# A change to a kernel

A Trainium2 kernel in raw Bass. Each change is traced through the code before it is run; then its result is given, and at the end why.

## The inputs

From the reference program:

~~~python
D_MODEL = 1024
BATCH = 1
SEQ = 256
DEPTH = 2
ATTN_HEADS = 8
HEAD_DIM = 64
ATTN_WIDTH = ATTN_HEADS * HEAD_DIM
LRU_BLOCKS = 8
LRU_BLOCK_W = 64
LRU_WIDTH = LRU_BLOCKS * LRU_BLOCK_W
MIX_WIDTH = ATTN_WIDTH + LRU_WIDTH
IN_COLS = 3 * ATTN_WIDTH + 2 * LRU_WIDTH
DILATED_PAIRS = ((128, 1), (512, 4), (2048, 16))
Q_BLOCK = 128
ROT_DIM = HEAD_DIM // 4
ROPE_THETA = 500000.0
ATTN_SCALE = 1.0 / math.sqrt(HEAD_DIM)
NEG_INF = -1e30
CONV_W = 4
LRU_C = 8.0
D_FF = 3584
N_EXPERTS = 8
TOP_K = 2
N_DENSE = (DEPTH + 1) // 2
N_MOE = DEPTH // 2
RMS_EPS = 1e-6
kernel_name = "hymba_dilated_rglru_moe_trunk"
_drawn_inputs = setup_inputs
def setup_inputs(seed: int = 0) -> dict:
    key = jax.random.key(seed)
    ks = jax.random.split(key, 26)
    f32 = jnp.float32
    def nrm(k, shape, fan_in):
        return jax.random.normal(k, shape, f32) * (fan_in ** -0.5)
    def gain(k, shape):
        return 1.0 + 0.02 * jax.random.normal(k, shape, f32)
    x = jax.random.normal(ks[0], (BATCH, SEQ, D_MODEL), f32)
    offset = jax.random.randint(ks[1], (BATCH, 1), 0, 4096, dtype=jnp.int32)
    positions = (offset + jnp.arange(SEQ, dtype=jnp.int32)[None, :]).astype(jnp.int32)
    u = jax.random.uniform(ks[2], (DEPTH, LRU_WIDTH), f32, 0.9, 0.999)
    a0 = u ** (1.0 / LRU_C)
    lru_lambda = jnp.log(a0) - jnp.log1p(-a0)
    return {
        "x": x,
        "positions": positions,
        "pre_mix_g": gain(ks[3], (DEPTH, D_MODEL)),
        "w_in": nrm(ks[4], (DEPTH, D_MODEL, IN_COLS), D_MODEL),
        "conv_w": nrm(ks[5], (DEPTH, CONV_W, LRU_WIDTH), CONV_W),
        "conv_b": 0.02 * jax.random.normal(ks[6], (DEPTH, LRU_WIDTH), f32),
        "w_rgate": nrm(ks[7], (DEPTH, LRU_BLOCKS, LRU_BLOCK_W, LRU_BLOCK_W), LRU_BLOCK_W),
        "b_rgate": 0.02 * jax.random.normal(ks[8], (DEPTH, LRU_WIDTH), f32),
        "w_igate": nrm(ks[9], (DEPTH, LRU_BLOCKS, LRU_BLOCK_W, LRU_BLOCK_W), LRU_BLOCK_W),
        "b_igate": 0.02 * jax.random.normal(ks[10], (DEPTH, LRU_WIDTH), f32),
        "lru_lambda": lru_lambda,
        "attn_out_g": gain(ks[11], (DEPTH, ATTN_WIDTH)),
        "lru_out_g": gain(ks[12], (DEPTH, LRU_WIDTH)),
        "w_out": nrm(ks[13], (DEPTH, MIX_WIDTH, D_MODEL), MIX_WIDTH),
        "post_mix_g": gain(ks[14], (DEPTH, D_MODEL)),
        "pre_ffn_g": gain(ks[15], (DEPTH, D_MODEL)),
        "post_ffn_g": gain(ks[16], (DEPTH, D_MODEL)),
        "dense_w_gate": nrm(ks[17], (N_DENSE, D_MODEL, D_FF), D_MODEL),
        "dense_w_up": nrm(ks[18], (N_DENSE, D_MODEL, D_FF), D_MODEL),
        "dense_w_down": nrm(ks[19], (N_DENSE, D_FF, D_MODEL), D_FF),
        "router_w": nrm(ks[20], (N_MOE, D_MODEL, N_EXPERTS), D_MODEL),
        "moe_w_gate": nrm(ks[21], (N_MOE, N_EXPERTS, D_MODEL, D_FF), D_MODEL),
        "moe_w_up": nrm(ks[22], (N_MOE, N_EXPERTS, D_MODEL, D_FF), D_MODEL),
        "moe_w_down": nrm(ks[23], (N_MOE, N_EXPERTS, D_FF, D_MODEL), D_FF),
    }
def setup_inputs(seed=0):
    import zlib
    import numpy as np
    out = dict(_drawn_inputs(seed))
    spreads = {}
    factors = {'b_rgate': 8.0, 'b_igate': 8.0}
    for name, (base, spread) in spreads.items():
        noise = np.random.default_rng([zlib.crc32(name.encode()), seed]).standard_normal(out[name].shape)
        drawn = base * np.exp(spread * noise) if base else spread * noise
        out[name] = __import__('jax').numpy.asarray(drawn.astype(out[name].dtype))
    for name, factor in factors.items():
        out[name] = (out[name] * factor).astype(out[name].dtype)
    return out
~~~

## The kernel

This version passes the check below. Parts that the changes do not touch are left out, as marked.

~~~python
from contextlib import ExitStack
import math
import numpy as np
import concourse.bass as bass
from concourse import mybir
F32 = mybir.dt.float32
F32R = mybir.dt.float32r
I32 = mybir.dt.int32
ALU = mybir.AluOpType
ACT = mybir.ActivationFunctionType
AX_X = mybir.AxisListType.X
P = 128
T = 256
TT = T // P
D = 1024
DK = D // P
LAYERS = 2
HEADS, DH = 8, 64
AW = HEADS * DH
LW = 512
LJ = LW // P
# ... lines 22 to 25 left out
EXPERTS = 8
EPS = 1e-6
NEG = -1e30
SCALE = 1.0 / math.sqrt(DH)
# ... lines 30 to 32 left out
AHEAD = 7
# ... lines 34 to 39 left out
C = 128
# ... lines 41 to 63 left out
for _l in range(LAYERS):
# ... lines 65 to 67 left out
        PRE += [(kind, 0, c) for kind, c in DENSE_UNITS]
NPRE = len(PRE)
assert NEU % RING == 0 and (2 * NEU) % AHEAD == 0
# ... lines 71 to 77 stand in the diff
              ("row0", EXPERTS), ("row_gap", EXPERTS), ("last", EXPERTS)]
def columns(table):
    at, out = 0, {}
# ... lines 81 to 86 left out
def constants():
# ... lines 88 to 101 left out
    put("chunk0", (np.arange(NCAND) // EXPERTS + 1)[None, :] * C)
    put("nth", np.arange(NEXTRA)[None, :] + 1)
    put("cand_e", (np.arange(NCAND) % EXPERTS)[None, :])
    put("row0", (np.arange(EXPERTS) * C)[None, :])
    put("row_gap", ((EXPERTS - 3) * C - np.arange(EXPERTS) * C)[None, :])
    put("last", (np.arange(EXPERTS) == EXPERTS - 1)[None, :] * C)
    return c
# ... lines 109 to 115 stand in the diff
            return ctx.enter_context(nc.sbuf_tensor(name, shape, dt))
        def sem(name):
            return ctx.enter_context(nc.semaphore(name))
        ring = sb("ring", [P, RING, UCOLS])
        w_hi = sb("w_hi", [P, AHEAD, HCOLS], F32R)
        w_lo = sb("w_lo", [P, AHEAD, HCOLS], F32R)
        xs = sb("xs", [P, TT, D])
        hn = sb("hn", [P, TT, D])
        hT_both = sb("hT_both", [P, DK, 2, T], F32R)
        gain = sb("gain", [P, 2, D])
# ... lines 126 to 132 left out
        lru_g = sb("lru_g", [P, LJ, T])
# ... lines 134 to 136 left out
        ones = sb("ones", [P, P])
# ... lines 138 to 144 left out
        sp = sb("sp", [P, 4, LAYERS * LJ])
        negmax = sb("negmax", [P, 2, TT])
        den = sb("den", [P, HEADS, TT])
        rden = sb("rden", [P, HEADS, TT])
        ssq = sb("ssq", [P, 10 * LAYERS])
# ... lines 150 to 158 stand in the diff
        top = sb("top", [P, 6, TT])
        mask_te = sb("mask_te", [P, TT, EXPERTS])
        slot = sb("slot", [P, TT, EXPERTS])
        cnt = sb("cnt", [P, EXPERTS])
# ... lines 163 to 172 left out
        pair_gate = sb("pair_gate", [P, 2, TT])
        u_pad = sb("u_pad", [P, LJ, T + TAPS - 1])
        extra_f = sb("extra_f", [P, 1 + NEXTRA])
# ... lines 176 to 181 stand in the diff
        masked = flat(lru_d)[:, 0:6 * P].rearrange("p (a c) -> p a c", a=2)
        probs = flat(lru_g)[:, 0:6 * P].rearrange("p (a c) -> p a c", a=2)
        probsT = flat(lru_a)[:, 0:6 * P].rearrange("p (a c) -> p a c", a=2)
# ... lines 185 to 189 left out
        pick = flat(lru_g)[:, 0:TT * C].rearrange("p (t c) -> p t c", t=TT)
# ... lines 191 to 194 left out
        hT_hi, hT_lo = hT_both[:, :, 0, :], hT_both[:, :, 1, :]
# ... lines 196 to 199 left out
        ps = [psum[:, i, :] for i in range(8)]
# ... lines 201 to 203 left out
        def cc(name, a=None, b=None):
            lo, hi = CON[name]
            return con[:, lo + (a or 0):(lo + b) if b is not None else hi]
        def pc(name, i):
            lo, _ = PAR[name]
            return par[:, lo + i:lo + i + 1]
        ident = cc("ident")
# ... lines 211 to 225 left out
        hn_ready = sem("hn_ready")
# ... lines 227 to 241 left out
        sqrt_ready = sem("sqrt_ready")
        rec_ready = sem("rec_ready")
        rec2_ready = sem("rec2_ready")
# ... lines 245 to 251 stand in the diff
        v_evac = sem("v_evac")
        rot_ready = sem("rot_ready")
        qk_tr = sem("qk_tr")
# ... lines 255 to 257 left out
        masked_ready = sem("masked_ready")
        probs_ready = sem("probs_ready")
        probs_tr = sem("probs_tr")
        probsT_ready = sem("probsT_ready")
        pv_done = sem("pv_done")
        o_ready = sem("o_ready")
        on_ready = sem("on_ready")
        o_tr = sem("o_tr")
        mixA_hi = sem("mixA_hi")
        mixA_ready = sem("mixA_ready")
        tile0_done = sem("tile0_done")
# ... lines 269 to 283 left out
        slots_mm = sem("slots_mm")
        routed = sem("routed")
        pick_ready = sem("pick_ready")
# ... lines 287 to 315 left out
        def _(sync):
            sync.dma_start(xs[:, 0, :], x[0]).then_inc(x_loaded[0], 16)
            sync.dma_start(xs[:, 1, :], x[1]).then_inc(x_loaded[1], 16)
            sync.dma_start(gain[:, 0, :], gains[0:1].partition_broadcast(P)).then_inc(pre_gain_loaded, 16)
            sync.dma_start(con[:, :], consts).then_inc(consts_loaded, 16)
            sync.dma_start(par[:, :], params).then_inc(params_loaded, 16)
# ... lines 322 to 353 left out
                sync.wait_ge(out_ready, o + 1)
                sync.dma_start(out[tt][:, d], xs[:, tt, d]).then_inc(stored, 16)
# ... lines 356 to 377 stand in the diff
                        pool.tensor_tensor(rstd[:, r:r + 1], ms[:, r:r + 1], mhalf[:, :],
                                           ALU.pow).then_inc(rstd_ready, 1)
                    if (layer, which) == (0, PRE_FFN):
                        pool.memset(flat(lru_g), 0.0).then_inc(rows_zero, 1)
                    if (layer, which) == (1, PRE_FFN):
# ... lines 383 to 397 left out
        def _(pe):
# ... lines 399 to 404 left out
            def warm(n, bank):
                for _ in range(n):
                    pe.matmul(ps[bank], ones[:, :], ones[:, :].unsqueeze(1).to_broadcast([P, 4, P]),
                              start=True, stop=True)
# ... lines 409 to 412 left out
            def hT(k, a=0, b=T):
                return hT_hi[:, k, a:b], hT_lo[:, k, a:b]
            def norm_transposes(layer, which):
# ... lines 416 to 421 left out
                for tt in range(TT):
                    if n > 0 and tt == 1:
                        warm(1, 2)
                    for b, bank in enumerate(NORM_BANKS):
                        if b % 2 == 0:
                            pe.wait_ge(hn_ready, 2 * (TT * n + tt) + b // 2 + 1)
# ... lines 428 to 433 left out
            def norm_wait(layer, which, s):
                pe.wait_ge(hT_ready, 4 * (2 * layer + (which == PRE_FFN)) + 2 * (s + 1))
# ... lines 436 to 456 left out
            def last_rows(n, stationary):
                pe.wait_ge(lo_ready, 2 * n + 2)
                for tt in range(TT):
                    for s in range(2):
                        for half in range(2):
                            w = cols(half_at(2 * n + s), half * 512, 512, D)(0)
                            mm = product(ps[2 + 2 * tt + half], stationary(s, tt), w, start=False, stop=(s == 1))
                        if tt == TT - 1:
                            mm.then_inc(half_done, 1)
                    if tt == 0:
                        mm.then_inc(tile0_done, 1)
            def mixer(layer):
# ... lines 469 to 497 left out
                def values(n, at, s, tt):
                    if tt == 0:
                        pe.wait_ge(lo_ready, 2 * n + s + 1)
                    w = cols(half_at(2 * n + s), 0, FC, FC)
                    for k in range(4):
                        mm = product(ps[2 + tt][:, at * FC:(at + 1) * FC], hT(4 * s + k, tt * P, (tt + 1) * P), w(k),
                                     start=(s == 0 and k == 0), stop=(s == 1 and k == 3))
                    if tt == TT - 1:
                        mm.then_inc(half_done, 1)
# ... lines 507 to 517 left out
                pe.wait_ge(msR_ready, layer + 1)
                turn_heads(1, 6)
                def scores(h):
                    if h % 4 == 0:
                        pe.wait_ge(qkT_ready, 4 * layer + h // 2 + 2)
                    if h >= 2:
                        pe.wait_ge(masked_ready, HEADS * layer + h)
# ... lines 525 to 537 left out
                def turn(h):
                    pe.wait_ge(probs_ready, HEADS * layer + h + 1)
                    if h >= 1:
                        pe.wait_ge(probsT_ready, HEADS * layer + h)
                    for b in range(3):
                        mm = pe.transpose(ps[1][:, b * P:(b + 1) * P], probs[:, h % 2, b * P:(b + 1) * P], ident)
                    mm.then_inc(probs_tr, 1)
                def weigh(h):
                    pe.wait_ge(probsT_ready, HEADS * layer + h + 1)
# ... lines 547 to 556 left out
                def project(n, s, k, tiles=range(TT)):
                    if 0 in tiles:
                        pe.wait_ge(lo_ready, 2 * n + s + 1)
                    for tt in tiles:
# ... lines 561 to 569 stand in the diff
                    if p == LJ:
                        pe.wait_ge(masked_ready, HEADS * (layer + 1))
                    i = p % LJ
                    project(first + 10 + i // 2, i % 2, LJ + i, (p // LJ,))
                for h in range(HEADS + 2):
                    if h < HEADS and h % 2 == 0:
# ... lines 576 to 607 stand in the diff
                    n += PRE_AT[("gate", 0, 0)]
                    bank = 6 if kind == "up" else 0
                    if kind == "gate" and c >= 1:
# ... lines 611 to 646 left out
            for k in range(DK):
                if k % 4 == 0:
                    norm_wait(1, PRE_FFN, k // 4)
                mm = product(ps[4][0:EXPERTS, 0:T], (rw_hi[:, k, :], rw_lo[:, k, :]), hT(k),
# ... lines 651 to 653 left out
            for tt in range(TT):
                mm = pe.transpose(ps[5][:, tt * EXPERTS:(tt + 1) * EXPERTS],
                                  logitsT[0:EXPERTS, tt * P:(tt + 1) * P], ident[0:EXPERTS, 0:EXPERTS])
# ... lines 657 to 668 stand in the diff
                        mm = pe.matmul(ps[bank][:, k * C:(k + 1) * C],
                                       hn[:, tt, (4 * b + k) * P:(4 * b + k + 1) * P], pick[:, tt, :],
                                       start=(tt == 0), stop=(tt == TT - 1))
                mm.then_inc(gathered, 1)
            def turn_rows(b, bank):
                for k in range(4):
                    mm = pe.transpose(ps[bank][:, k * C:(k + 1) * C], rows_in[:, (4 * b + k) * P:(4 * b + k + 1) * P],
                                      ident)
                return mm
            warm(1, 6)
            pe.wait_ge(pick_ready, 1)
# ... lines 680 to 749 left out
        def _(act):
            act.dma_start(pos_i[:, :], positions).then_inc(pos_loaded, 16)
            def load_layer(layer):
                if layer == 0:
                    act.wait_ge(cleared, 2)
                else:
                    act.wait_ge(gates_mm, LJ * layer)
                for h in range(2):
# ... lines 758 to 763 stand in the diff
                              .partition_broadcast(P)).then_inc(gain_loaded, 16)
            def load_pre_gain(n):
                act.wait_ge(hn_ready, 2 * TT * n)
                act.dma_start(gain[:, 0, :], gains[n:n + 1].partition_broadcast(P)).then_inc(pre_gain_loaded, 16)
            split_next = [0]
            def split_hi(h, item=None):
                n = h // 2
                loaded, done = 16 * (n // RING + 1), h - AHEAD + 1
# ... lines 772 to 777 left out
                act.activation(w_hi[:, h % AHEAD, :], ring[:, n % RING, (h % 2) * HCOLS:(h % 2 + 1) * HCOLS],
                               ACT.Copy).then_inc(hi_ready, 1)
            def keep_up(units, halves=AHEAD):
                while split_next[0] < 2 * units + halves:
                    split_hi(split_next[0])
                    split_next[0] += 1
            def sumsq(r, rows):
                if r >= 1:
                    act.wait_ge(sumsq_ready, r)
                act.activation(junk[:, 0:rows.free_size()], rows, ACT.Square,
                               accum_out=ssq[:, r:r + 1]).then_inc(sumsq_ready, 1)
# ... lines 789 to 798 left out
            def norm_hi(layer, which):
                n = 2 * layer + (which == PRE_FFN)
                for b, bank in enumerate(NORM_BANKS):
# ... lines 802 to 804 left out
                    act.activation(hT_hi[:, 2 * b:2 * b + 2, :], ps[bank].rearrange("p (a t) -> p a t", a=2),
                                   ACT.Copy).then_inc(hT_hi_ready, 1)
            def small_functions():
                act.wait_ge(params_loaded, 16)
                a, b = PAR["router_w"]
                act.activation(rw_hi[:, :, :], par[:, a:b].rearrange("p (k e) -> p k e", k=DK),
                               ACT.Copy).then_inc(rw_hi_ready, 1)
# ... lines 812 to 814 left out
                act.activation(sp[:, 1, :], sp[:, 0, :], ACT.Exp, scale=-1.0).then_inc(explam_ready, 1)
            sumsq_x(0, PRE_MIX)
            def mixer(layer):
                first = PRE_AT[("in", layer, 0)]
                norm_hi(layer, PRE_MIX)
                keep_up(first)
# ... lines 821 to 827 stand in the diff
                                   ACT.Copy).then_inc(u_evac, 1)
                    keep_up(first + i + 1)
# ... lines 830 to 837 left out
                for j in range(LJ):
# ... lines 839 to 841 left out
                    act.activation(lru_b[:, j, :], bank[:, T:2 * T], ACT.Sigmoid,
                                   bias=pc("b_igate", layer * LJ + j)).then_inc(sigmoids, 1)
                act.wait_ge(sigmoids, LJ * (layer + 1))
                for j in range(LJ):
                    act.activation(lru_d[:, j, :], lru_a[:, j, :], ACT.Exp,
                                   scale=sp[:, 2, layer * LJ + j:layer * LJ + j + 1]).then_inc(decay_ready, 1)
                act.wait_ge(decay_ready, LJ * (layer + 1))
                for j in range(LJ):
                    act.activation(lru_a[:, j, :], lru_a[:, j, :], ACT.Tanh,
                                   scale=sp[:, 3, layer * LJ + j:layer * LJ + j + 1]).then_inc(tanh_ready, 1)
# ... lines 852 to 859 left out
                def heads_hi(half, bank):
                    act.wait_ge(qk_tr, 2 * layer + half + 1)
                    for hi, b in ((q_hi, bank), (k_hi, bank + 1)):
                        act.activation(hi[:, 2 * half:2 * half + 2, :], ps[b].rearrange("p (a t) -> p a t", a=2),
                                       ACT.Copy).then_inc(qkT_hi_ready, 1)
                def values_out(half):
                    act.wait_ge(half_done, 2 * (first + 9 + half))
                    d = slice(half * FC, (half + 1) * FC)
                    act.activation(v_at[:, :, d], psum[:, 2:4, d], ACT.Copy).then_inc(v_evac, 1)
                heads_hi(0, 0)
                values_out(0)
                heads_hi(1, 6)
                for h in range(HEADS):
                    act.wait_ge(masked_ready, HEADS * layer + h + 1)
                    for tt, c in enumerate((slice(0, P), slice(P, 3 * P))):
                        ins = act.activation(probs[:, h % 2, c], masked[:, h % 2, c], ACT.Exp, scale=-1.0,
                                             bias=negmax[:, h % 2, tt:tt + 1], accum_out=den[:, h, tt:tt + 1])
# ... lines 877 to 883 stand in the diff
                                                 scale=pc("lru_out_g", layer * LJ + j))
                        ins.then_inc(mixR_hi, 1)
                    if h == 3:
                        keep_up(first + 9)
                    if h == 4:
                        keep_up(first + 9, AHEAD + 1)
                    if h == 5:
                        keep_up(first + 10)
                for tt in range(TT):
# ... lines 893 to 906 stand in the diff
                sumsq(stat(layer, POST_MIX, 1), tokens_of(1))
                sumsq_x(layer, PRE_FFN)
                norm_hi(layer, PRE_FFN)
# ... lines 910 to 915 stand in the diff
            for n, (kind, c) in enumerate(DENSE_UNITS):
                if (kind, c) == ("gate", 2):
                    act.wait_ge(rows_zero, 1)
                    act.dma_start(x_rows.rearrange("(m c) d -> c m d", c=C),
                                  flat(lru_g).unsqueeze(1).to_broadcast([P, NITEM + 1, D])).then_inc(y_stored, 16)
                    act.dma_start(y_rows[(EXPERTS - 1) * C:, :].rearrange("(m c) d -> c m d", c=C),
                                  flat(lru_g).unsqueeze(1).to_broadcast([P, NEXTRA + 1, D])).then_inc(y_stored, 16)
                if kind == "gate":
# ... lines 924 to 926 left out
                    act.activation(gate_sum, psum[:, 0:2, T:2 * T], ACT.Copy).then_inc(gate_copied, 1)
                if kind == "up":
                    act.wait_ge(half_done, 2 * (n0 + n + 1))
                    act.activation(prod[:, c % 2, :].rearrange("p (f t) -> p f t", f=FPC), psum[:, 6:8, T:2 * T],
                                   ACT.Copy).then_inc(up_copied, 1)
# ... lines 932 to 937 left out
                if kind == "up":
                    act.wait_ge(prod_ready, c + 1)
                    act.activation(act_hi[:, FPC * (c % 2):FPC * (c % 2 + 1), :],
                                   prod[:, c % 2, :].rearrange("p (f t) -> p f t", f=FPC),
                                   ACT.Copy).then_inc(act_hi_ready, 1)
            act.wait_ge(tile0_done, 2)
# ... lines 944 to 949 left out
            act.activation(top[:, 3, :], top[:, 2, :], ACT.Exp).then_inc(exp_diff, 1)
            def tok_hi(first):
                for b, bank in enumerate((7, 3)):
                    act.wait_ge(gathered, first + (b + 1))
                    act.activation(hT_hi[:, 4 * b:4 * b + 4, 0:C], ps[bank].rearrange("p (k c) -> p k c", k=4),
                                   ACT.Copy).then_inc(tok_hi_ready, 1)
# ... lines 956 to 958 left out
            def expert_item(item, final):
                def turned_hi(c):
                    act.wait_ge(prod_tr, item * ENC + (c + 1))
                    act.activation(act_hi[:, :, (c % 2) * P:(c % 2 + 1) * P], ps[6].rearrange("p (f c) -> p f c", f=ETC),
                                   ACT.Copy).then_inc(act_hi_ready, 1)
                for n, (kind, c, i) in enumerate(EXPERT_UNITS):
# ... lines 965 to 971 left out
                    if final and (kind, c, i) == ("gate", 1, 0):
                        act.wait_ge(y_stored, item * 16 + 32)
                        act.activation(ssq[:, 0:1], eps[:, :], ACT.Copy).then_inc(y_all, 1)
                    if final and (kind, c, i) == ("down", 0, 1):
                        act.wait_ge(pick_tr, 1)
                        act.activation(pick_gT, ps[7][:, 0:T], ACT.Copy).then_inc(pick_gT_ready, 1)
                    if not final and (kind, c, i) == ("down", ENC - 1, 0):
                        tok_hi(item * 2 + 2)
                    if (kind, c, i) == ("down", ENC - 1, 1):
                        if final:
                            act.wait_ge(down0_done, 1)
                            act.activation(ye[:, 0:512], ps[4], ACT.Copy).then_inc(ye0_ready, 1)
                        else:
                            act.wait_ge(half_done, item * (2 * NEU) + 2 * (NPRE + NEU))
                            act.wait_ge(y_stored, item * 16 + 32)
                            act.activation(ye, psum[:, 4:6, :].rearrange("p a b -> p (a b)"),
                                           ACT.Copy).then_inc(ye_ready, 1)
# ... lines 989 to 1001 left out
        def _(dve):
            links = [0]
            def link(ins):
                links[0] += 1
                ins.then_inc(dve_chain, 1)
                dve.wait_ge(dve_chain, links[0])
            split_next = [0]
            def split_lo(h, item=None):
                ready = h + 1 if item is None else item * (2 * NEU) + (h + 1)
                dve.wait_ge(hi_ready, ready)
                dve.tensor_tensor(w_lo[:, h % AHEAD, :],
                                  ring[:, (h // 2) % RING, (h % 2) * HCOLS:(h % 2 + 1) * HCOLS],
                                  w_hi[:, h % AHEAD, :].bitcast(F32), ALU.subtract).then_inc(lo_ready, 1)
            def keep_up(units, halves=AHEAD):
                while split_next[0] < 2 * units + halves:
                    split_lo(split_next[0])
                    split_next[0] += 1
            def minus(dst, value, hi):
                return dve.tensor_tensor(dst, value, hi.bitcast(F32), ALU.subtract)
            dve.memset(ones[:, :], 1.0).then_inc(cleared, 1)
# ... lines 1022 to 1074 left out
            def normalise(layer, which):
                n = 2 * layer + (which == PRE_FFN)
                dve.wait_ge(pre_gain_loaded, 16 * (n + 1))
                for tt in range(TT):
                    r = stat(layer, which, tt)
                    dve.wait_ge(rstd_ready, r + 1)
                    for d in (slice(0, D // 2), slice(D // 2, D)):
                        dve.scalar_tensor_tensor(out=hn[:, tt, d], in0=xs[:, tt, d], scalar=rstd[:, r:r + 1],
                                                 in1=gain[:, 0, d], op0=ALU.mult, op1=ALU.mult).then_inc(hn_ready, 1)
                for b, bank in enumerate(NORM_BANKS):
# ... lines 1085 to 1087 left out
                    minus(hT_lo[:, 2 * b:2 * b + 2, :], ps[bank].rearrange("p (a t) -> p a t", a=2),
                          hT_hi[:, 2 * b:2 * b + 2, :]).then_inc(hT_ready, 1)
            def post_norm(layer, which, src):
                dve.wait_ge(gain_loaded, 16 * (2 * layer + (which == POST_FFN) + 1))
                for tt in range(TT):
# ... lines 1093 to 1097 left out
                    dve.scalar_tensor_tensor(out=xs[:, tt, :], in0=hn[:, tt, :], scalar=rstd[:, r:r + 1],
                                             in1=xs[:, tt, :], op0=ALU.mult, op1=ALU.add).then_inc(x_updated, 1)
            def from_banks(tt):
                return psum[:, 2 + 2 * tt:4 + 2 * tt, :].rearrange("p a b -> p (a b)")
            def rotate(layer, half, tt):
# ... lines 1103 to 1114 left out
                dve.tensor_tensor(t2, rot[:, 2, :, :], rot[:, 3, :, :], ALU.add).then_inc(rot_ready, 1)
            def mixer(layer):
# ... lines 1117 to 1126 left out
                for j in range(LJ):
# ... lines 1128 to 1131 left out
                    for t in range(1, TAPS):
                        ins = dve.scalar_tensor_tensor(out=lru_y[:, j, :], in0=u_pad[:, j, t:t + T], scalar=w[t],
# ... lines 1134 to 1136 left out
                    ins.then_inc(conv_ready, 1)
# ... lines 1138 to 1152 left out
                def heads_lo(half, bank):
                    for i, (hi, lo, b) in enumerate(((q_hi, q_lo, bank), (k_hi, k_lo, bank + 1))):
                        t = slice(2 * half, 2 * half + 2)
                        dve.wait_ge(qkT_hi_ready, 4 * layer + 2 * half + i + 1)
                        minus(lo[half], ps[b].rearrange("p (a t) -> p a t", a=2), hi[:, t, :]).then_inc(qkT_ready, 1)
# ... lines 1158 to 1160 left out
                for j in range(LJ):
                    ins = dve.tensor_tensor_scan(lru_a[:, j, :], lru_d[:, j, :], lru_b[:, j, :], 0.0,
# ... lines 1163 to 1170 left out
                keep_up(first + 6)
                keep_up(first + 7)
                heads_in(1)
                heads_lo(0, 0)
                dve.wait_ge(ssR_ready, layer + 1)
                sums = ps[4][:, 0:TT * EXPERTS].rearrange("p (t e) -> p t e", t=TT)
# ... lines 1177 to 1182 stand in the diff
                def mask_head(h):
                    dve.wait_ge(scores_ready, HEADS * layer + h + 1)
                    if h >= 2:
                        dve.wait_ge(probs_ready, HEADS * layer + h - 1)
                    bank = ps[SCORE_BANKS[h % 2]]
                    for tt, c, of_mask in ((0, slice(0, P), cc("mask", P, T)), (1, slice(P, 3 * P), cc("mask"))):
                        ins = dve.tensor_tensor_reduce(masked[:, h % 2, c], bank[:, c], of_mask, -SCALE, -3 * SCALE * NEG,
                                                       ALU.add, ALU.min, negmax[:, h % 2, tt:tt + 1])
                    ins.then_inc(masked_ready, 1)
                def turned(h):
                    dve.wait_ge(probs_tr, HEADS * layer + h + 1)
                    if h >= 2:
# ... lines 1195 to 1210 stand in the diff
                                                           scalar=pc("lru_out_g", layer * LJ + j),
# ... lines 1212 to 1217 stand in the diff
                        keep_up(first + 9, AHEAD + 1)
                    if h == 6:
                        keep_up(first + 10)
                dve.wait_ge(probs_ready, HEADS * (layer + 1))
                link(dve.reciprocal(rden[:, :, :], den[:, :, :]))
                dve.wait_ge(pv_done, HEADS * (layer + 1))
                for tt in range(TT):
                    dve.tensor_tensor(o_at[:, tt, :].rearrange("p (h d) -> p h d", d=DH),
                                      ps[6 + tt].rearrange("p (h d) -> p h d", d=DH),
                                      rden[:, :, tt:tt + 1].to_broadcast([P, HEADS, DH]),
                                      ALU.mult).then_inc(o_ready, 1)
                for tt in range(TT):
# ... lines 1230 to 1252 stand in the diff
            for n, (kind, c) in enumerate(DENSE_UNITS):
                if kind == "gate":
                    dve.wait_ge(gate_copied, c + 1)
                    dve.tensor_tensor(gate_sum, gate_sum, psum[:, 0:2, 0:T], ALU.add).then_inc(gate_summed, 1)
                if kind == "up":
                    two = [v[:, c % 2, :].rearrange("p (f t) -> p f t", f=FPC) for v in (prod, silu)]
                    dve.wait_ge(up_copied, c + 1)
                    link(dve.tensor_tensor(two[0], two[0], psum[:, 6:8, 0:T], ALU.add))
# ... lines 1261 to 1264 left out
                if kind == "up":
                    f = slice(FPC * (c % 2), FPC * (c % 2 + 1))
                    dve.wait_ge(act_hi_ready, c + 1)
                    minus(act_lo[:, f, :], two[0], act_hi[:, f, :]).then_inc(act_ready, 1)
            post_norm(0, POST_FFN, from_banks)
            dve.wait_ge(x_updated, TT * 2)
            mixer(1)
# ... lines 1272 to 1302 stand in the diff
                    minus(hT_lo[:, 4 * b:4 * b + 4, 0:C], ps[bank].rearrange("p (k c) -> p k c", k=4),
                          hT_hi[:, 4 * b:4 * b + 4, 0:C]).then_inc(tok_ready, 1)
            def by_chunk(v):
                return v.rearrange("p (m e) -> p m e", e=EXPERTS)
            chunks = [P, NCHUNK - 1, EXPERTS]
            link(dve.tensor_tensor(by_chunk(cand[:, 0, :]), cnt[:, :].unsqueeze(1).to_broadcast(chunks),
                                   by_chunk(cc("chunk0")), ALU.is_gt))
# ... lines 1310 to 1369 left out
            def last_picks():
# ... lines 1371 to 1373 left out
                for tt in range(TT):
                    ins = dve.tensor_scalar(pick_g[:, tt, :], cc("iota", 0, C), slot[:, tt, EXPERTS - 1:EXPERTS],
                                            last_gate[:, 2, tt:tt + 1], ALU.is_equal, ALU.mult)
                ins.then_inc(pick_g_ready, 1)
            def paired(tt):
                dve.wait_ge(y_gathered[tt], 16 * 2)
                link(dve.tensor_scalar(qk[:, tt, :], qk[:, tt, :], pair_gate[:, 0, tt:tt + 1], None, ALU.mult))
                dve.scalar_tensor_tensor(out=qk[:, tt, :], in0=hn[:, tt, :], scalar=pair_gate[:, 1, tt:tt + 1],
                                         in1=qk[:, tt, :], op0=ALU.mult, op1=ALU.add).then_inc(y_ready, 1)
# ... lines 1383 to 1386 left out
            dve.wait_ge(gain_loaded, 16 * 2 * LAYERS)
            for o, bank in enumerate(COMB_BANKS):
# ... lines 1389 to 1391 left out
                dve.tensor_tensor(dst, dst, ps[bank], ALU.add).then_inc(comb_added, 1)
# ... lines 1393 to 1395 left out
            for tt in range(TT):
                r = stat(1, POST_FFN, tt)
                dve.wait_ge(rstd_ready, r + 1)
                for d in (slice(0, 512), slice(512, D)):
                    dve.scalar_tensor_tensor(out=xs[:, tt, d], in0=hn[:, tt, d], scalar=rstd[:, r:r + 1],
                                             in1=xs[:, tt, d], op0=ALU.mult, op1=ALU.add).then_inc(out_ready, 1)
def kernel(**inputs):
# ... lines 1403 to 1405 left out
    keep = np.ascontiguousarray
# ... lines 1407 to 1424 left out
    def gate_block(w):
        return w.reshape(LAYERS, LJ, 2, 64, 64).transpose(0, 2, 3, 1, 4)
    arrays = {
        "x": keep(a["x"].reshape(TT, P, D)),
        "positions": keep(a["positions"].reshape(TT, P).transpose(1, 0)),
        "consts": constants(),
# ... lines 1431 to 1436 stand in the diff
        "out_units": rows_in_units(a["w_out"]),
        "dense_gate": columns_in_units(a["dense_w_gate"])[0],
# ... lines 1439 to 1451 left out
~~~

## The check

Each version is built for the chip and then run in the instruction-level simulator with its race detector on. The run must end, and the outputs must be finite and agree with the reference within bounds. A version can fail by a data race, a semaphore race, a deadlock, NaN or inf, wrong values, a read of memory that it has not written, or a refusal by the build. The simulator fills memory that was never written with NaN and refuses most reads of bytes that still belong to an earlier tile. The race detector takes semaphore waits and drains, with what follows from them, as order. Queue order serves between TensorE's matmuls and transposes, except in the row-tile case below; on another engine it does not order a compute instruction's write after an earlier compute instruction's read, whatever the distance. It also counts as data races, when nothing orders them, two engines on one PSUM bank and 32-partition quadrant, reads included; two matmuls from different row tiles of one tiling mode into one bank and quadrant; and two Pool instructions in which different Q7 cores both read or both write the same 16 partitions, the cores being counted from each operand's start partition. A wait on an engine's compute instruction covers its earlier compute instructions. Most reads of SBUF or PSUM bytes last written under another tensor's name are refused, padding included.

## Change 1, to the kernel above

~~~diff
--- before.py
+++ after.py
@@ -71,7 +71,7 @@
 PRE_AT = {u: n for n, u in enumerate(PRE)}
 PARAM_COLS = [("conv_w", LAYERS * LJ * TAPS),
               ("conv_b", LAYERS * LJ), ("b_rgate", LAYERS * LJ), ("b_igate", LAYERS * LJ),
-              ("lru_lambda", LAYERS * LJ), ("attn_out_g", LAYERS * LJ), ("lru_out_g", LAYERS * LJ),
+              ("lru_lambda", LAYERS * LJ), ("lru_out_g", LAYERS * LJ),
               ("router_w", DK * EXPERTS)]
 CONST_COLS = [("ident", P), ("tri", P), ("iota", P), ("mask", T), ("inv_freq", HALF),
               ("first", EXPERTS), ("chunk0", NCAND), ("cand_e", NCAND), ("nth", NEXTRA),
@@ -109,7 +109,7 @@
 PRE_MIX, ATTN, POST_MIX, PRE_FFN, POST_FFN = range(5)
 def stat(layer, which, tt):
     return (layer * 5 + which) * TT + tt
-def build(nc, x, positions, consts, params, gains, gate_blocks, in_units, out_units,
+def build(nc, x, positions, consts, params, gains, attn_gains, gate_blocks, in_units, out_units,
           dense_gate, dense_up, dense_down, moe_gate, moe_up, moe_down, out):
     with ExitStack() as ctx:
         def sb(name, shape, dt=F32):
@@ -150,9 +150,10 @@
         ms = sb("ms", [P, 10 * LAYERS])
         rstd = sb("rstd", [P, 10 * LAYERS])
         mhalf = sb("mhalf", [P, 1])
-        phalf = sb("phalf", [P, TT])
         msR = sb("msR", [P, TT])
-        sqrtR = sb("sqrtR", [P, LAYERS, TT])
+        invR = sb("invR", [P, TT])
+        scaleA = sb("scaleA", [P, LAYERS, TT])
+        epsA = sb("epsA", [P, LAYERS, TT])
         epsR = sb("epsR", [P, LAYERS, TT])
         eps = sb("eps", [P, 1])
         lg = sb("lg", [P, 6, TT, EXPERTS])
@@ -176,6 +177,7 @@
         extra_i = sb("extra_i", [P, 1 + NEXTRA], I32)
         def flat(t):
             return t[:, :, :].rearrange("p a b -> p (a b)")
+        attn_g = gain[:, 0, 0:AW]
         v_at = hn[:, :, 0:AW]
         o_at = hn[:, :, AW:2 * AW]
         rot_at = hn[:, :, AW:AW + 4 * HEADS * HALF].rearrange("p t (a h d) -> p t a h d", a=4, d=HALF)
@@ -245,7 +247,8 @@
         ssR_ready = sem("ssR_ready")
         msR_ready = sem("msR_ready")
         epsR_ready = sem("epsR_ready")
-        sqrtR_ready = sem("sqrtR_ready")
+        epsA_ready = sem("epsA_ready")
+        attn_g_loaded = sem("attn_g_loaded")
         mixR_hi = sem("mixR_hi")
         mixR_ready = sem("mixR_ready")
         qk_evac = sem("qk_evac")
@@ -356,22 +359,23 @@
             sync.wait_ge(stored, 16 * 2 * TT)
         @block.gpsimd
         def _(pool):
-            pool.memset(phalf[:, :], 0.5)
             pool.memset(mhalf[:, :], -0.5).then_inc(pool_chain, 1)
             n = 1
             for layer in range(LAYERS):
                 for which in (PRE_MIX, ATTN, POST_MIX, PRE_FFN, POST_FFN):
-                    width = AW if which == ATTN else D
                     if which == ATTN:
-                        pool.wait_ge(msR_ready, layer + 1)
-                        pool.tensor_tensor(sqrtR[:, layer, :], msR[:, :], phalf[:, :], ALU.pow).then_inc(sqrtR_ready, 1)
+                        pool.wait_ge(epsA_ready, layer + 1)
                     if which == POST_MIX:
                         pool.wait_ge(epsR_ready, layer + 1)
                     for tt in range(TT):
                         r = stat(layer, which, tt)
                         pool.wait_ge(sumsq_ready, r + 1)
-                        floor = epsR[:, layer, tt:tt + 1] if which == POST_MIX else EPS
-                        pool.tensor_scalar(ms[:, r:r + 1], ssq[:, r:r + 1], 1.0 / width, floor,
+                        share, floor = 1.0 / D, EPS
+                        if which == ATTN:
+                            share, floor = scaleA[:, layer, tt:tt + 1], epsA[:, layer, tt:tt + 1]
+                        if which == POST_MIX:
+                            floor = epsR[:, layer, tt:tt + 1]
+                        pool.tensor_scalar(ms[:, r:r + 1], ssq[:, r:r + 1], share, floor,
                                            ALU.mult, ALU.add).then_inc(pool_chain, 1)
                         n += 1
                         pool.wait_ge(pool_chain, n)
@@ -561,9 +565,10 @@
                         for half in range(2):
                             w = cols(half_at(2 * n + s), half * 512, 512, D)(0)
                             mm = product(ps[2 + 2 * tt + half], hT(k, tt * P, (tt + 1) * P), w,
-                                         start=(k == LJ), stop=False)
+                                         start=(k == LJ), stop=(k == LJ - 1))
                     if TT - 1 in tiles:
                         mm.then_inc(half_done, 1)
+                    return mm
                 def recurrent(p):
                     if p == 0:
                         pe.wait_ge(mixR_ready, layer + 1)
@@ -576,32 +581,33 @@
                         scores(h)
                     if h == 0:
                         pe.wait_ge(v_evac, 2 * layer + 1)
-                        values(first + 9, 1, 0, 0)
-                    if h < 3:
-                        values(first + 9, 1, (h + 1) // 2, (h + 1) % 2)
-                    if h == 3:
-                        warm(1, 5)
+                    if h < 2:
+                        values(first + 9, 1, h, 0)
+                        values(first + 9, 1, h, 1)
                     if h >= 4:
                         recurrent(h - 4)
                     if h >= 2:
                         weigh(h - 2)
+                    if h == 3:
+                        warm(1, 5)
                     if 1 <= h <= HEADS:
                         turn(h - 1)
                 recurrent(6)
-                warm(2, 1)
-                pe.wait_ge(on_ready, TT * (layer + 1))
-                for b in range(2):
-                    for k in (2 * b, 2 * b + 1):
-                        for tt in range(TT):
-                            mm = pe.transpose(ps[b][:, (k % 2) * T + tt * P:(k % 2) * T + tt * P + P],
-                                              o_at[:, tt, k * P:(k + 1) * P], ident)
+                warm(2, 5)
+                def turn_out(tt):
+                    pe.wait_ge(on_ready, TT * layer + tt + 1)
+                    for k in range(LJ):
+                        mm = pe.transpose(ps[tt][:, k * P:(k + 1) * P], o_at[:, tt, k * P:(k + 1) * P], ident)
                     mm.then_inc(o_tr, 1)
+                turn_out(0)
                 recurrent(7)
-                pe.wait_ge(mixA_ready, 2 * layer + 1)
-                for i in range(2):
-                    project(first + 12, i, i)
-                pe.wait_ge(mixA_ready, 2 * (layer + 1))
-                last_rows(first + 13, lambda s, tt: hT(2 + s, tt * P, (tt + 1) * P))
+                turn_out(1)
+                for tt in range(TT):
+                    pe.wait_ge(mixA_ready, 2 * layer + tt + 1)
+                    for k in range(LJ):
+                        mm = project(first + 12 + k // 2, k % 2, k, (tt,))
+                    if tt == 0:
+                        mm.then_inc(tile0_done, 1)
             def dense():
                 norm_transposes(0, PRE_FFN)
                 for n, (kind, c) in enumerate(DENSE_UNITS):
@@ -657,12 +663,10 @@
             mm.then_inc(logits_ready, 1)
             warm(2, 6)
             pe.wait_ge(mask_ready, 1)
-            pe.matmul(ps[4][:, 0:EXPERTS], cc("tri"), mask_te[:, 0, :], start=True, stop=True)
-            pe.matmul(ps[4][:, EXPERTS:2 * EXPERTS], ones[:, :], mask_te[:, 0, :], start=True, stop=False)
-            pe.matmul(ps[4][:, EXPERTS:2 * EXPERTS], cc("tri"), mask_te[:, 1, :], start=False, stop=True)
-            pe.matmul(ps[4][:, 2 * EXPERTS:3 * EXPERTS], ones[:, :], mask_te[:, 0, :], start=True, stop=False)
-            pe.matmul(ps[4][:, 2 * EXPERTS:3 * EXPERTS], ones[:, :], mask_te[:, 1, :],
-                      start=False, stop=True).then_inc(slots_mm, 1)
+            both = mask_te[:, :, :].rearrange("p t e -> p (t e)")
+            pe.matmul(ps[4][:, 0:TT * EXPERTS], cc("tri"), both, start=True, stop=False)
+            pe.matmul(ps[4][:, EXPERTS:2 * EXPERTS], ones[:, :], mask_te[:, 0, :], start=False, stop=True)
+            pe.matmul(ps[4][:, 2 * EXPERTS:4 * EXPERTS], ones[:, :], both, start=True, stop=True).then_inc(slots_mm, 1)
             def gather(b, bank):
                 for k in range(4):
                     for tt in range(TT):
@@ -758,6 +762,8 @@
                     act.dma_start(blocks[h * 64:(h + 1) * 64, :, :, h * 64:(h + 1) * 64],
                                   gate_blocks[layer, h]).then_inc(blocks_loaded[h], 16)
                 load_post_gain(2 * layer)
+                act.wait_ge(hn_ready, 2 * TT * (2 * layer + 1))
+                act.dma_start(attn_g, attn_gains[layer:layer + 1].partition_broadcast(P)).then_inc(attn_g_loaded, 16)
             def load_post_gain(n):
                 act.wait_ge(x_updated, TT * n)
                 act.dma_start(gain[:, 1, :], gains[LAYERS * 2 + n:LAYERS * 2 + n + 1]
@@ -821,7 +827,6 @@
                 if layer == 0:
                     small_functions()
                 load_layer(layer)
-                load_pre_gain(2 * layer + 1)
                 for i in range(2):
                     act.wait_ge(half_done, 2 * (first + i + 1))
                     act.activation(u_pad[:, 2 * i:2 * i + 2, TAPS - 1:], psum[:, 2 * i:2 * i + 2, 0:T],
@@ -877,7 +882,6 @@
                     ins.then_inc(probs_ready, 1)
                     if h == 1:
                         keep_up(first + 8, AHEAD + 1)
-                    if h == 2:
                         values_out(1)
                         for j in range(LJ):
                             ins = act.activation(hT_hi[:, LJ + j, :], lru_y[:, j, :], ACT.Identity,
@@ -893,14 +897,13 @@
                     act.wait_ge(o_ready, TT * layer + tt + 1)
                     sumsq(stat(layer, ATTN, tt), o_at[:, tt, :])
                 keep_up(first + 11)
-                for b in range(2):
-                    act.wait_ge(o_tr, 2 * layer + b + 1)
-                    for k in (2 * b, 2 * b + 1):
-                        ins = act.activation(hT_hi[:, k, :], ps[b][:, (k % 2) * T:(k % 2 + 1) * T], ACT.Identity,
-                                             scale=pc("attn_out_g", layer * LJ + k))
-                    ins.then_inc(mixA_hi, 1)
+                for tt in range(TT):
+                    act.wait_ge(o_tr, 2 * layer + tt + 1)
+                    act.activation(hT_hi[:, 0:LJ, tt * P:(tt + 1) * P], ps[tt].rearrange("p (k c) -> p k c", k=LJ),
+                                   ACT.Copy).then_inc(mixA_hi, 1)
+                act.wait_ge(on_ready, TT * (layer + 1))
+                load_pre_gain(2 * layer + 1)
                 keep_up(first + 12)
-                keep_up(first + 13)
                 act.wait_ge(tile0_done, 2 * layer + 1)
                 sumsq(stat(layer, POST_MIX, 0), tokens_of(0))
                 act.wait_ge(half_done, 2 * (first + 14))
@@ -910,6 +913,7 @@
                 load_post_gain(2 * layer + 1)
                 if layer + 1 < LAYERS:
                     load_pre_gain(2 * layer + 2)
+                keep_up(first + 13)
                 keep_up(first + 14)
             mixer(0)
             n0 = PRE_AT[("gate", 0, 0)]
@@ -1177,6 +1181,9 @@
                 dve.tensor_scalar(msR[:, :], sums[:, :, 0], 1.0 / LW, EPS, ALU.mult, ALU.add).then_inc(msR_ready, 1)
                 dve.wait_ge(msR_ready, layer + 1)
                 dve.tensor_scalar(epsR[:, layer, :], msR[:, :], EPS, None, ALU.mult).then_inc(epsR_ready, 1)
+                link(dve.reciprocal(invR[:, :], msR[:, :]))
+                dve.tensor_scalar(scaleA[:, layer, :], invR[:, :], 1.0 / AW, None, ALU.mult)
+                dve.tensor_scalar(epsA[:, layer, :], invR[:, :], EPS, None, ALU.mult).then_inc(epsA_ready, 1)
                 for tt in range(TT):
                     rotate(layer, 1, tt)
                 keep_up(first + 8)
@@ -1195,16 +1202,15 @@
                         dve.wait_ge(pv_done, HEADS * layer + h - 1)
                     dve.tensor_copy(probsT[:, h % 2, :], ps[1][:, 0:3 * P]).then_inc(probsT_ready, 1)
                 for h in range(HEADS + 1):
-                    if h < HEADS:
+                    if h < HEADS and h % 2 == 0:
                         mask_head(h)
+                        mask_head(h + 1)
                     if h == 1:
                         dve.wait_ge(half_done, 2 * (first + 9) + 1)
                         heads_lo(1, 6)
                     if h >= 1:
                         turned(h - 1)
                     if h == 2:
-                        keep_up(first + 8, AHEAD + 1)
-                    if h == 3:
                         dve.wait_ge(mixR_hi, layer + 1)
                         for j in range(LJ):
                             ins = dve.scalar_tensor_tensor(out=hT_lo[:, LJ + j, :], in0=lru_y[:, j, :],
@@ -1212,6 +1218,8 @@
                                                            in1=hT_hi[:, LJ + j, :].bitcast(F32),
                                                            op0=ALU.mult, op1=ALU.subtract)
                         ins.then_inc(mixR_ready, 1)
+                    if h == 3:
+                        keep_up(first + 8, AHEAD + 1)
                     if h == 4:
                         keep_up(first + 9)
                     if h == 5:
@@ -1230,23 +1238,19 @@
                     r = stat(layer, ATTN, tt)
                     dve.wait_ge(rstd_ready, r + 1)
                     if tt == 0:
-                        dve.wait_ge(sqrtR_ready, layer + 1)
-                    dve.tensor_scalar(o_at[:, tt, :], o_at[:, tt, :], rstd[:, r:r + 1], sqrtR[:, layer, tt:tt + 1],
-                                      ALU.mult, ALU.mult).then_inc(on_ready, 1)
+                        dve.wait_ge(attn_g_loaded, 16 * (layer + 1))
+                    dve.scalar_tensor_tensor(out=o_at[:, tt, :], in0=o_at[:, tt, :], scalar=rstd[:, r:r + 1],
+                                             in1=attn_g, op0=ALU.mult, op1=ALU.mult).then_inc(on_ready, 1)
                 keep_up(first + 11)
-                for b in range(2):
-                    dve.wait_ge(mixA_hi, 2 * layer + b + 1)
-                    for k in (2 * b, 2 * b + 1):
-                        ins = dve.scalar_tensor_tensor(out=hT_lo[:, k, :], in0=ps[b][:, (k % 2) * T:(k % 2 + 1) * T],
-                                                       scalar=pc("attn_out_g", layer * LJ + k),
-                                                       in1=hT_hi[:, k, :].bitcast(F32),
-                                                       op0=ALU.mult, op1=ALU.subtract)
-                    ins.then_inc(mixA_ready, 1)
+                for tt in range(TT):
+                    dve.wait_ge(mixA_hi, 2 * layer + tt + 1)
+                    minus(hT_lo[:, 0:LJ, tt * P:(tt + 1) * P], ps[tt].rearrange("p (k c) -> p k c", k=LJ),
+                          hT_hi[:, 0:LJ, tt * P:(tt + 1) * P]).then_inc(mixA_ready, 1)
                 keep_up(first + 12)
-                keep_up(first + 13)
                 post_norm(layer, POST_MIX, from_banks)
                 dve.wait_ge(x_updated, TT * (2 * layer + 1))
                 normalise(layer, PRE_FFN)
+                keep_up(first + 13)
                 keep_up(first + 14)
             mixer(0)
             n0 = PRE_AT[("gate", 0, 0)]
@@ -1272,31 +1276,35 @@
             dve.wait_ge(logitsT_ready, 1)
             dve.tensor_copy(logitsT[0:EXPERTS, :], ps[4][0:EXPERTS, 0:T]).then_inc(logitsT_copied, 1)
             dve.wait_ge(logits_ready, 1)
-            link(dve.tensor_copy(lg[:, 0, :, :], ps[5][:, 0:TT * EXPERTS].rearrange("p (t e) -> p t e", t=TT)))
+            logits = ps[5][:, 0:TT * EXPERTS].rearrange("p (t e) -> p t e", t=TT)
             def col(i):
                 return top[:, i, :].unsqueeze(2).to_broadcast([P, TT, EXPERTS])
-            first = cc("first").unsqueeze(1).to_broadcast([P, TT, EXPERTS])
             def one_hot(logits, best, dst):
                 link(dve.tensor_reduce(top[:, best, :], logits, AX_X, ALU.max))
-                link(dve.tensor_tensor(lg[:, 4, :, :], logits, col(best), ALU.is_equal))
-                link(dve.tensor_tensor(lg[:, 4, :, :], lg[:, 4, :, :], first, ALU.mult))
+                for tt in range(TT):
+                    ins = dve.scalar_tensor_tensor(out=lg[:, 4, tt, :], in0=logits[:, tt, :],
+                                                   scalar=top[:, best, tt:tt + 1], in1=cc("first"),
+                                                   op0=ALU.is_equal, op1=ALU.mult)
+                link(ins)
                 link(dve.tensor_reduce(top[:, 4, :], lg[:, 4, :, :], AX_X, ALU.max))
                 link(dve.tensor_tensor(dst, lg[:, 4, :, :], col(4), ALU.is_equal))
-            one_hot(lg[:, 0, :, :], 0, lg[:, 1, :, :])
-            link(dve.scalar_tensor_tensor(out=lg[:, 2, :, :], in0=lg[:, 1, :, :], scalar=NEG, in1=lg[:, 0, :, :],
+            one_hot(logits, 0, lg[:, 1, :, :])
+            link(dve.scalar_tensor_tensor(out=lg[:, 2, :, :], in0=lg[:, 1, :, :], scalar=NEG, in1=logits,
                                           op0=ALU.mult, op1=ALU.add))
             one_hot(lg[:, 2, :, :], 1, lg[:, 3, :, :])
             dve.tensor_tensor(mask_te[:, :, :], lg[:, 1, :, :], lg[:, 3, :, :], ALU.add).then_inc(mask_ready, 1)
             dve.tensor_tensor(top[:, 2, :], top[:, 1, :], top[:, 0, :], ALU.subtract).then_inc(top_diff, 1)
             dve.wait_ge(slots_mm, 1)
             dve.wait_ge(mask_ready, 1)
-            dve.tensor_copy(cnt[:, :], ps[4][:, 2 * EXPERTS:3 * EXPERTS])
             link(dve.tensor_tensor(slot[:, :, :], ps[4][:, 0:TT * EXPERTS].rearrange("p (t e) -> p t e", t=TT),
                                    mask_te[:, :, :], ALU.mult))
-            link(dve.tensor_scalar(slot[:, :, :], slot[:, :, :], -1.0, None, ALU.add))
             for tt in range(TT):
-                ins = dve.tensor_scalar(pick[:, tt, :], cc("iota", 0, C), slot[:, tt, 0:1], None, ALU.is_equal)
+                ins = dve.tensor_scalar(pick[:, tt, :], cc("iota", 0, C), 1.0, slot[:, tt, 0:1], ALU.add, ALU.is_equal)
             ins.then_inc(pick_ready, 1)
+            dve.wait_ge(pick_ready, 1)
+            dve.tensor_scalar(slot[:, :, :], slot[:, :, :], -1.0, None, ALU.add)
+            link(dve.tensor_reduce(cnt[:, :], ps[4][:, 2 * EXPERTS:4 * EXPERTS].rearrange("p (t e) -> p e t", t=TT),
+                                   AX_X, ALU.add))
             def tok_lo(first):
                 for b, bank in enumerate((7, 3)):
                     dve.wait_ge(tok_hi_ready, first + (b + 1))
@@ -1431,6 +1439,7 @@
         "params": keep(np.concatenate([parts[n] for n, _ in PARAM_COLS], axis=1)),
         "gains": keep(np.concatenate([np.stack([a["pre_mix_g"], a["pre_ffn_g"]], axis=1).reshape(2 * LAYERS, D),
                                       np.stack([a["post_mix_g"], a["post_ffn_g"]], axis=1).reshape(2 * LAYERS, D)])),
+        "attn_gains": keep(a["attn_out_g"]),
         "gate_blocks": keep(np.stack([gate_block(a["w_rgate"]), gate_block(a["w_igate"])], axis=3)),
         "in_units": keep(np.concatenate([columns_in_half_units(a["w_in"][:, :, halves]),
                                          columns_in_units(a["w_in"][:, :, 2 * AW:])], axis=1)),
~~~

### Trace

1. Hunks in order.
 - `PARAM_COLS` drops `attn_out_g`; `build` gains `attn_gains`.
 - `phalf` and `sqrtR` go; `invR`, `scaleA`, `epsA` arrive (a few bytes per partition).
 - `attn_g = gain[:, 0, 0:AW]` aliases the pre-norm gain slot. `epsA_ready` and `attn_g_loaded` replace `sqrtR_ready`.
 - Pool: the ATTN statistic takes pointer scalars `scaleA`, `epsA`.
 - PE mixer: `stop` flag, `project` returns `mm`, `values` reordered, `warm(1, 5)` moved, `warm(2, 1)` becomes `warm(2, 5)`, attention transposes per token tile into `ps[tt]`, output projection per tile with `tile0_done`.
 - PE routing: slot and count matmuls in `ps[4]`.
 - ACT: attention gain DMA, later pre-gain load, `values_out(1)` and `mixR_hi` at h == 1, `mixA` per tile, `keep_up` moves.
 - DVE: `invR`/`scaleA`/`epsA`, paired `mask_head`, `mixA` per tile, routing from PSUM, pick before the -1.
 - Host: `attn_gains` array.

2. Is the attention statistic still the same number? Old: rstd·sqrt(msR), with rstd = (ssq/AW + EPS)^-0.5. New: `ms` = ssq·(1/AW)/msR + EPS/msR, whose -0.5 power is sqrt(msR)·(ssq/AW+EPS)^-0.5. Equal. `link(dve.reciprocal(invR...))` makes `invR` visible before its two readers. `scaleA` carries no increment, but `epsA_ready` sits on the next DVE instruction, and a wait covers earlier ones, so Pool's `pool.wait_ge(epsA_ready, layer + 1)` covers both. Rewriting `invR` in layer 1 follows `rstd_ready` waits that descend from epsA. Two fp32 [P,1] pointer scalars share a dtype, as the Trainium skill's vector page on scalar operands asks.

3. Can the gain slot be overwritten under a reader? The `attn_g` DMA waits `hn_ready, 2*TT*(2*layer+1)`: 4 in layer 0, 12 in layer 1. Each `normalise` gives 4 increments, so the PRE_MIX reads are finished. DVE waits `attn_g_loaded, 16*(layer+1)` before using it. The pre-FFN gain load follows `act.wait_ge(on_ready, TT*(layer+1))`, which both `scalar_tensor_tensor` readers have incremented; they in turn waited for the first DMA. Both the write-after-write and the write-after-read hold.

4. Does the reordered head loop deadlock? The `scores(h)` body is partly left out; it is called at even h only, waiting `masked_ready` for h, so it must serve pairs. DVE h=0 masks 0 and 1. PE h=1 finishes `values(first+9,1,1,·)`, then `turn(0)` on probs 1. PE h=2 needs masked 2: given. DVE h=2 masks 2 and 3 (probs 1 and 2: ACT h=0 and 1 give them), then `turned(1)`, then waits `mixR_hi`. ACT reaches that at h=1 after `values_out(1)`, which waits half_done 2(first+10), given by PE h=1. At h=6, masks 6 and 7 need probs 5 and 6, both of heads already masked. No cycle.

5. The values order is s0 tt0, s0 tt1, s1 tt0, s1 tt1. Bank 2+tt gets `start` at s=0, k=0 and columns FC onward, after `v_evac` 2*layer+1. half_done still rises once per half, at tt=1. ACT writes `hT_hi[:, 4..7]` only after both halves are done, so the values' reads are over. `lru_y` is covered by the `masked_ready` wait before it.

6. `warm(1, 5)` at h == 3 now follows `weigh(1)`. Does it overwrite scores still unread? `weigh(1)` waits `probsT_ready` 2, from `turned(1)`, which DVE issues after `mask_head(3)`. Heads 2 and 3 have been read by then, whichever score bank they occupy. Nothing accumulates in bank 5 yet: `recurrent(0)` first runs at h == 4, with p // LJ = 0. This one is safe.

7. `warm(2, 5)` after `recurrent(6)`: what lives in bank 5? `project` writes `ps[2 + 2 * tt + half]`. `recurrent(p)` passes tiles `(p // LJ,)` with LJ = 4:
 - p=0..3: tt=0, banks 2 and 3;
 - p=4: tt=1, k=4, `start=(k == LJ)` true, banks 4 and 5;
 - p=5, 6: tt=1, k=5, 6, accumulated into banks 4 and 5;
 - then `warm(2, 5)`; then `turn_out(0)`; then p=7: k=7, start False.
 
 `warm` issues `pe.matmul(ps[bank], ones[:, :], ones...[P, 4, P], start=True, stop=True)`: 4·128 = 512 columns on 128 partitions, the whole bank. The Trainium skill's PSUM page says a matmul with `first_mm` clears the bits of the bank and overwrites the elements it writes. So the k=4, 5, 6 sums in bank 5 are replaced by 128.0 (128 ones summed), and their bits are set again. The second warm matmul does the same.

8. Does anything restore bank 5? `recurrent(7)` and the attention passes k=0..3 for tt=1 all have start False, since only k == 4 starts, so they add onto 128.0. `from_banks(1)` is `psum[:, 4:6, :]`, the tile post_norm consumes. Every element of tokens 128..255, features 512..1023 therefore holds 128 plus a partial sum. The old `warm(2, 1)` aimed at bank 1, which `turn_out(1)` now fills; bank 5 is not idle at that point.

9. Would this show as a race instead? All the writers are TensorE in queue order. The readers of bank 5 before it are covered by `masked_ready, HEADS*(layer+1)` at p == LJ. The data are finite, so neither NaN nor an unwritten read arises. Post-mix normalisation keeps the result finite but mostly constant: about 128 against order-one values, swamping the row's RMS.

10. Remaining places. `turn_out(tt)` fills one bank with 4·128 columns; ACT copies it, DVE subtracts after `mixA_hi`, and PE waits `mixA_ready` 2*layer+tt+1. `tile0_done` totals 1, 2, 3 over mixer, dense, mixer, matching 2*layer+1 and the dense wait of 2. half_done still gains four for first+12 and first+13, on tt=1. `keep_up(first+11)` splits up to half 2·first+28, needing 2·first+22 halves done, which `recurrent(5)` gives; that covers every half the tile 0 pass reads.

11. Routing: columns 0..15 start, 8..15 accumulate, then 16..31 start afresh; the clear touches bits only, after the earlier group ended. `pick` compares iota+1 with the masked slot, and unpicked tokens have 0, never matched. The -1 follows `pick_ready`. Each DVE instruction has at most one PSUM tensor input. Sound.

12. Weighing: no race, cycle or build refusal appears in the printed lines, though some loop bodies are left out. The certain fault on every schedule is `warm(2, 5)` erasing three recurrent partial products for tile 1 and seeding 128, in both layers. The forecast is finite output far from the reference.

Verdict before the run: it gives wrong values (chance of passing: 3 in 100).

### Result

The version failed with a data race.

~~~text
RaceCondition: Single-core race (core 0)
WRITE(lru_g) without proper synchronization with prior op READ(lru_g) which is PE instruction #470, but this WRITE is only synchronized with PE instructions through #466.
Prior Instruction I-1534 :  PE Matmult wait:S[probsT_ready]>=1 out=[dt.float32@psum_set+512:[[4096, 128], [1, 128]]] in=[dt.float32@con_set:[[699, 128], [1, 128]], dt.float32@lru_g_set+384:[[1024, 128], [1, 128]]] start_tensor_calc=True stop_tensor_calc=True is_transpose=True tile_size=(128, 128) tile_position=(0, 0) 
Current Instruction I-5770 : ACT Activation wait:S[masked_ready]>=4 out=[dt.float32@lru_g_set+384:[[1024, 128], [1, 128]], dt.float32@den_set+6:[[16, 128], [1, 1]]] in=[dt.float32@lru_d_set+384:[[1024, 128], [1, 128]], dt.float32@negmax_set+2:[[4, 128], [1, 1]], -1, 0] func=ActivationFunctionType.Exp 
~~~

## Trying a fix

The message's PE read is the first transpose of `turn(1)`: it waits `probsT_ready` 1 and reads `probs[:, 1, 0:P]`, which is `lru_g` at 384. The ACT write is the Exp of head 3, which takes the same slot and waits only `masked_ready` 4. Before the change `mask_head(3)` followed `turned(1)`, whose `probs_tr` wait covered that read. The paired `mask_head(h + 1)` now comes before `turned(h - 1)`, so heads 3, 5 and 7 lose that order. The Exp of head h must wait `probs_tr` `HEADS * layer + h - 1`; waiting on ACT keeps the pairs. Separately, `warm(2, 5)` overwrites the open sums of `recurrent(4)` to `recurrent(6)` in bank 5, as steps 7 and 8 find. Bank 1 is free there: `weigh(7)` waited for `turned(7)`, and `turn_out(1)` overwrites it later.

~~~diff
--- before.py
+++ after.py
@@ -594,5 +594,5 @@
                         turn(h - 1)
                 recurrent(6)
-                warm(2, 5)
+                warm(2, 1)
                 def turn_out(tt):
                     pe.wait_ge(on_ready, TT * layer + tt + 1)
@@ -877,4 +877,6 @@
                 for h in range(HEADS):
                     act.wait_ge(masked_ready, HEADS * layer + h + 1)
+                    if h >= 2:
+                        act.wait_ge(probs_tr, HEADS * layer + h - 1)
                     for tt, c in enumerate((slice(0, P), slice(P, 3 * P))):
                         ins = act.activation(probs[:, h % 2, c], masked[:, h % 2, c], ACT.Exp, scale=-1.0,
~~~

Head h waits for `turn(h - 2)`, which needs only `probs_ready` h - 1 and earlier evacuations, so ACT should meet no cycle; the halves that `recurrent(0)` to `recurrent(2)` read are all split by the end of `keep_up(first + 8)`. Bank 5 keeps its sums, and bank 1 has no unread data. The remaining risk is a fault hidden behind the first: the routing matmuls in bank 4, aliases in left-out lines, or mixed scalars in `pick`. That leaves a pass likely. Chance of passing: 82 in 100.

The patched version passed the check.

The run confirms that the patched version passes; it was not run on a chip. The patch cures the race with real order: the Exp of heads 3, 5 and 7 gives up starting before the transposes of `turn(h - 2)`. At even heads the wait repeats order that `masked_ready` already carried. The paired masks stay. No run tested either hunk alone, so the effect of `warm(2, 1)` is not separately proven. No further place needs mending in the printed lines.

## Why change 1 failed

The rule is the check's: a write on one engine after another engine's read of the same bytes needs order through semaphores. Before the change the wait in `turned(1)` passed that order through `masked_ready` to ACT.

The second fault has its own rule, the one that step 7 cites: a matmul with `first_mm` clears the bank's bits over the quadrants it writes and overwrites its output, so an open sum in that bank is lost. Before the change the two warm matmuls after `recurrent(6)` went to bank 1.

A chip is exposed too: the Trainium skill's architecture overview says engines run independently and unsynchronised access to the same memory is a real hazard. An early ACT would feed head 3's values into head 1's transpose; an actual overwrite is not run.

The trace in hindsight. Step 4 is where the fault was missed. Its deadlock answer stands, but it took the paired `mask_head(h + 1)` only as a deadlock question ("No cycle") and never asked what the old order protected. Step 9 tested races for bank 5 alone, and step 12's finding of no race in the printed lines is therefore false.

Steps 7 and 8 hold as arithmetic: `warm(2, 5)` does overwrite partial sums that `recurrent` left in bank 5. It is a second fault, with its numerical effect not run because the race stopped the failing version first. The patched version does not have it.

To carry over. When a producer is moved ahead of another wait on its own engine, as `mask_head(h + 1)` ahead of `turned(h - 1)`, recount what its semaphore still proves to every engine waiting on it, above all for reuse of two-slot buffers.
